# A change to a kernel

A Trainium2 kernel in raw Bass. Each change is traced through the code before it is run; then its result is given, and at the end why.

## The inputs

From the reference program:

~~~python
D_MODEL = 1024
BATCH = 1
SEQ = 256
DEPTH = 2
MIX_WIDTH = D_MODEL
LRU_WIDTH = MIX_WIDTH // 2
LRU_BLOCKS = 8
LRU_BLOCK_DIM = LRU_WIDTH // LRU_BLOCKS
CONV_WIDTH = 4
LRU_C = 8.0
N_HEADS = 8
HEAD_DIM = (MIX_WIDTH - LRU_WIDTH) // N_HEADS
N_KV = 2
Q_PER_KV = N_HEADS // N_KV
NSA_WIDTH = N_HEADS * HEAD_DIM
KV_WIDTH = N_KV * HEAD_DIM
N_BRANCHES = 3
CMP_BLOCK = 32
CMP_STRIDE = 16
SEL_BLOCK = 64
SEL_TOPN = 16
WINDOW = 512
Q_BLOCK = 128
FORCE_BONUS = 1e4
NEG = -1e30
PEER_HEADS = 8
PEER_KEYS = 128
PEER_TOPK = 16
PEER_KEY_DIM = 128
N_EXPERTS = PEER_KEYS * PEER_KEYS
PEER_CHUNK = 512
IN_SPLITS = (LRU_WIDTH, LRU_WIDTH, NSA_WIDTH, KV_WIDTH, KV_WIDTH, KV_WIDTH, KV_WIDTH, KV_WIDTH, KV_WIDTH, N_HEADS * N_BRANCHES)
IN_COLS = sum(IN_SPLITS)
ALPHA = (2 * DEPTH) ** 0.25
BETA = (8 * DEPTH) ** -0.25
LN_EPS = 1e-5
DEPTH_2 = 1
GRID_W = 64
CTX_LEN = 256
EPS = 1e-6
N_MOD = 6
MLA_V = 128
MLA_HEADS = D_MODEL // MLA_V
MLA_NOPE = 128
MLA_ROPE = 64
ROPE_BASE = 10000.0
def setup_inputs(seed=0):
    out = dict(first_inputs(seed))
    for name, value in second_inputs(seed + 1).items():
        if name != "x":
            out[name + "_2"] = value
    return out
def setup_inputs(seed=0):
    import zlib
    import numpy as np
    out = dict(_drawn_inputs(seed))
    spreads = {}
    factors = {'lru_ba': 8.0,
     'lru_bx': 7.646,
     'cmp_pos_k': 7.918,
     'cmpk_b1': 8.0,
     'cmpk_b2': 200.0,
     'cmpv_b1': 3.554,
     'gn_lru_g': 3.535,
     'gn_nsa_g': 3.478,
     'ctx_2': 3.578,
     'norm_mix_g_2': 8.0,
     'mla_q_norm_g_2': 8.0,
     'mla_kv_norm_g_2': 8.0,
     'hg_lb_logits_2': 4.856,
     'hg_norm_g_2': 6.984,
     'norm_ffn_g_2': 16.516,
     'b_router_2': 33.584,
     'b_gate_up_2': 64.0,
     'b_down_2': 200.0,
     'final_norm_g_2': 27.806}
    for name, (base, spread) in spreads.items():
        noise = np.random.default_rng([zlib.crc32(name.encode()), seed]).standard_normal(out[name].shape)
        drawn = base * np.exp(spread * noise) if base else spread * noise
        out[name] = jnp.asarray(drawn.astype(out[name].dtype))
    for name, factor in factors.items():
        out[name] = (out[name] * factor).astype(out[name].dtype)
    return out
~~~

## The kernel

This version passes the check below. Parts that the changes do not touch are left out, as marked.

~~~python
from contextlib import ExitStack
import numpy as np
import concourse.bass as bass
from concourse import mybir
F32 = mybir.dt.float32
BF16 = mybir.dt.bfloat16
F32R = mybir.dt.float32r
U32 = mybir.dt.uint32
I32 = mybir.dt.int32
ALU = mybir.AluOpType
ACT = mybir.ActivationFunctionType
AX = mybir.AxisListType
MUL, ADD, SUB, MAX, MIN, EQ = ALU.mult, ALU.add, ALU.subtract, ALU.max, ALU.min, ALU.is_equal
ALPHA = 4.0 ** 0.25
NSLOT = 3
PIECE = 4096
HALF = PIECE // 2
HELD = 64
# ... lines 19 to 24 stand in the diff
EXTRA = 15
LEVELS = [64, 32, 16, 8, 4, 2, 1]
C_ID, C_ONE, C_IOTA, C_I16, C_PERM, C_VAL, C_E5, C_E6, C_CB, C_MF, C_MB, C_COS, C_SIN = (
    0, 128, 256, 384, 400, 528, 529, 530, 531, 771, 1027, 1283, 1539)
NC_COLS = 1795
# ... lines 30 to 32 left out
NP_COLS = 1939
(Q_NMG, Q_QNG, Q_KVG, Q_LBL, Q_HGN, Q_NFG, Q_BR, Q_WR, Q_FNG) = (
    0, 8, 14, 16, 48, 49, 57, 89, 345)
NQ_COLS = 353
# ... lines 37 to 42 left out
        assert key not in self if self.counting else self[key] == (sem, n), key
# ... lines 44 to 46 left out
        self.sem, self.at, self.e, self.n, self.known = sem, at, None, 0, {}
    def begin(self, e):
        self.e, self.n, self.known = e, 0, {}
    def wait_ge(self, sem, n):
        if n > self.known.get(sem, 0):
            self.known[sem] = n
            if self.e is not None:
                self.e.wait_ge(sem, n)
    def settle(self, lag):
        self.wait_ge(self.sem, self.n - lag)
    def mark(self, *key):
        self.at.put(key if len(key) > 1 else key[0], self.sem, self.n)
class Tensor(Engine):
# ... lines 60 to 65 left out
    def mm(self, o, pairs):
        n = len(pairs)
        for i, (l, r) in enumerate(pairs):
            self.one(o, l, r, i == 0, i == n - 1, i == n - 1)
# ... lines 70 to 74 left out
class Scalar(Engine):
    def act(self, o, i, f, bias=None, scale=1.0, acc=None):
        self.settle(0)
        kw = {}
        if bias is not None:
            kw["bias"] = bias
        if acc is not None:
            kw["accum_out"] = acc
        if self.e is not None:
            self.e.activation(o, i, f, scale=scale, **kw).then_inc(self.sem, 1)
        self.n += 1
class Vector(Engine):
    def tt(self, o, a, b, op, lag=0):
        self.settle(lag)
        if self.e is not None:
            self.e.tensor_tensor(o, a, b, op).then_inc(self.sem, 1)
        self.n += 1
    def ts(self, o, a, s1, s2, o1, o2, lag=0):
        self.settle(lag)
        if self.e is not None and o2 is None:
            self.e.tensor_scalar(o, a, s1, None, o1).then_inc(self.sem, 1)
        elif self.e is not None:
            self.e.tensor_scalar(o, a, s1, s2, o1, o2).then_inc(self.sem, 1)
        self.n += 1
    def stt(self, o, a, s, b, o1, o2, lag=0):
        self.settle(lag)
        if self.e is not None:
            self.e.scalar_tensor_tensor(out=o, in0=a, scalar=s, in1=b, op0=o1, op1=o2).then_inc(self.sem, 1)
        self.n += 1
    def cp(self, o, i, lag=0):
# ... lines 105 to 113 left out
    def recip(self, o, i, lag=0):
        self.settle(lag)
        if self.e is not None:
            self.e.reciprocal(o, i).then_inc(self.sem, 1)
        self.n += 1
    def memset(self, o, v, lag=0):
# ... lines 120 to 123 left out
    def scan(self, o, a, b, v, o1, o2, lag=0):
# ... lines 125 to 128 left out
    def bn_stats(self, o, i, lag=0):
# ... lines 130 to 133 left out
    def bn_aggr(self, o, i, lag=0):
# ... lines 135 to 138 left out
    def max8(self, o, i, lag=0):
# ... lines 140 to 143 left out
    def find8(self, o, v, i, lag=0):
# ... lines 145 to 148 left out
    def drop8(self, o, v, i, by, lag=0):
# ... lines 150 to 153 left out
    def where(self, o, mask, i, lag=0):
# ... lines 155 to 162 left out
class Slots:
    def __init__(self, bufs, at):
        self.bufs, self.at, self.place = list(bufs), at, {}
        self.restart()
    def restart(self):
        self.n, self.tenant = 0, [None] * len(self.bufs)
    def follow(self, other, first):
        self.n, self.tenant = 0, other.tenant[first:first + len(self.bufs)]
    def take(self, *key):
        i = self.n % len(self.bufs)
        self.n += 1
        before, self.tenant[i], self.place[key] = self.tenant[i], key, i
        return self.bufs[i], self.at["back", before] if before else (None, 0)
    def of(self, *key):
        return self.bufs[self.place[key]] if key in self.place else self.bufs[0]
    def back(self, q, *key):
        self.at.put(("back", key), q.sem, q.n)
class Ring:
    def __init__(self, places, at):
        self.places, self.at, self.place = list(places), at, {}
        self.restart(len(places))
    def restart(self, first):
        self.tenant = [None] * (2 * len(self.places))
        self.in_turn(range(first))
    def in_turn(self, places):
        self.n, self.turns = 0, [2 * p + h for p in places for h in range(2)]
    def take(self, cols, *key):
        wide = cols > HALF
        if wide and self.n % 2:
            self.n += 1
        i = self.turns[self.n % len(self.turns)]
        self.n += 1 + wide
        before = [k for k in self.tenant[i:i + 1 + wide] if k]
        self.tenant[i:i + 1 + wide] = [key] * (1 + wide)
        self.place[key] = i
        return i, [self.at["back", k] for k in before]
    def half(self, i):
        return self.places[i // 2][:, i % 2 * HALF:]
    def of(self, *key):
        return self.half(self.place.get(key, 0))
# ... lines 203 to 205 left out
    def back(self, q, *key):
        self.at.put(("back", key), q.sem, q.n)
def bc(ap, axis, n):
    ap = ap.unsqueeze(axis)
    shape = list(ap.shape)
    shape[axis] = n
    return ap.broadcast_to(shape)
def build(nc, d, out):
    with ExitStack() as ctx:
        def sb(name, cols, dt=F32):
            return ctx.enter_context(nc.sbuf_tensor(name, [128, cols], dt))
        def sem(name):
            return ctx.enter_context(nc.semaphore(name))
        at = Marks()
        P = Tensor(sem("pe_steps"), at)
        V = Vector(sem("dve_steps"), at)
        A = Scalar(sem("act_steps"), at)
        G = Vector(sem("pool_steps"), at)
        S = Sync(None, at)
        with nc.sbuf_tensor("ring", [128, NSLOT * PIECE], F32) as ring_t:
# ... lines 226 to 228 left out
        xT_t = sb("xT", 2048)
        cst = sb("cst", NC_COLS)
        pp = sb("pp", NP_COLS)
        mq = sb("mq", 64)
        mod_t = sb("mod", 96)
        sc_t = sb("sc", 256)
        mod = mod_t[:, :].rearrange("p (j v) -> p j v", v=2)
        sc = sc_t[:, :].rearrange("p (c r) -> p c r", r=32)
        ARENA = (212800 - 4 * (NSLOT * PIECE + 4096 + NC_COLS + NP_COLS + 416)) // 4 // 8 * 8
        with nc.sbuf_tensor("arena", [128, ARENA], F32) as arena:
# ... lines 239 to 242 left out
        bank = [ctx.enter_context(nc.psum_tensor(f"bank{i}", [128, 512], F32)) for i in range(8)]
        x3 = xtok[:, :].rearrange("p (t n) -> p t n", t=2)
        xT = xT_t[:, :].rearrange("p (c t) -> p c t", c=8)
# ... lines 246 to 256 left out
        ones = cst[:, C_ONE:C_ONE + 128]
        iota = cst[:, C_IOTA:C_IOTA + 128]
        def par(c, n=1):
            return pp[:, c:c + n]
        ring = Ring([ring_t[:, i * PIECE:(i + 1) * PIECE] for i in range(NSLOT)], at)
        s_ring = [sem(f"ring{i}_landed") for i in range(2 * NSLOT)]
        fills = [0] * (2 * NSLOT)
        banks = Slots(bank, at)
# ... lines 265 to 268 left out
        def load(src, cols, *key):
            i, before = ring.take(cols, *key)
            load_at(i, before, src, cols, *key)
        def load_at(i, before, src, cols, *key):
            fills[i] += 1
            for s, n in before:
                S.wait_ge(s, n)
            S.dma(ring.half(i)[:, 0:cols], src, s_ring[i])
            at.put(("landed", key), s_ring[i], 16 * fills[i])
        def once(dst, src, *key):
            name = "_".join(str(k) for k in key)
            if name not in s_landed:
                s_landed[name] = sem(f"{name}_landed")
            S.dma(dst, src, s_landed[name])
            at.put(("landed", key), s_landed[name], 16)
        def end_stage(q, name, *stage):
            q.mark("end", name, *stage)
        def after_stage(q, *stage):
            for name in "PVAG":
                q.wait_ge(*at[("end", name, *stage)])
        def to_xT_pe(src3, tk, bufs, *key):
            for a in (0, 4):
                b, (s, n) = bufs.take("xT", a, tk, *key)
                P.wait_ge(s, n)
                P.wait_ge(*at[("ln out", tk, *key)])
                for j in range(4):
                    P.tr(b[:, j * 128:j * 128 + 128], src3[:, tk, (a + j) * 128:(a + j) * 128 + 128], ident)
                P.mark("xT turned", a, tk, *key)
        def to_xT_act(tk, bufs, *key):
            for a in (0, 4):
                b = bufs.of("xT", a, tk, *key)
                A.wait_ge(*at[("xT turned", a, tk, *key)])
# ... lines 301 to 311 stand in the diff
                form(t, 0)
                V.bn_stats(st[:, 2 * t, :], z[:, t, 0:512])
                form(t, 1)
                V.bn_stats(st[:, 2 * t + 1, :], z[:, t, 512:1024])
                V.bn_aggr(mv[:, t, 0:2], st[:, 2 * t:2 * t + 2, :])
                V.mark("ln var", t, *key)
                V.wait_ge(*at["landed", ln])
                gb = ring.of(*ln)
                V.stt(z[:, t, :], z[:, t, :], mv[:, t, 0:1], gb[:, 0:1024], SUB, MUL)
                V.wait_ge(*at[("ln std", t, *key)])
                V.recip(mv[:, t, 3:4], mv[:, t, 2:3], lag=1)
                V.stt(dst[:, t, :], z[:, t, :], mv[:, t, 3:4], gb[:, 1024:2048], MUL, ADD)
                V.mark("ln out", t, *key)
            ring.back(V, *ln)
# ... lines 326 to 362 left out
        def mix_first(q, l, *names):
            if l == 0:
                for k in names:
                    q.wait_ge(*at["landed", (k,)])
        def sp_mixing(l):
# ... lines 368 to 370 left out
            if l:
                S.wait_ge(*at["routed", l - 1])
# ... lines 373 to 391 left out
        def pe_mod_turn(j):
            b, (s, n) = banks.take("modT", j)
            P.wait_ge(s, n)
            P.wait_ge(*at["mod rows", j])
            P.tr(b[:, 0:128], mod_rows[j % 2], ident)
            P.mark("mod turned", j)
        def pe_mod(j):
# ... lines 399 to 402 left out
            P.wait_ge(*at["landed", ("w_mod", j)])
# ... lines 404 to 411 left out
        def dve_mod_turn(j):
            b = banks.of("modT", j)
            V.wait_ge(*at["mod turned", j])
# ... lines 415 to 417 left out
        def dve_mod(j):
            if j % 6:
                dve_mod_turn(j - 1)
            V.wait_ge(*at["mod", j])
# ... lines 422 to 424 left out
        def act_silu(l):
            if l == 0:
                A.wait_ge(*at["landed", ("mq",)])
# ... lines 428 to 449 left out
        def pe_turns(l, i):
            tk, br = its[i]
            n_, nt = (15, 1) if br == 0 else (128, tk + 1)
# ... lines 453 to 462 left out
        def pe_compress(l, n_):
            b, (s, n) = banks.take("cmp", l, n_)
            P.wait_ge(s, n)
            P.wait_ge(*at["landed", ("cmp_w1", l, n_)])
# ... lines 467 to 471 left out
        def pe_compressed(l, n_):
# ... lines 473 to 475 left out
            P.wait_ge(*at["cmp gelu", l, n_])
# ... lines 477 to 500 left out
        def pe_in(l, j, half):
            P.wait_ge(*at["landed", ("w_inA", l, j)])
# ... lines 503 to 511 left out
        def pe_in_half(l, j, tk):
            P.wait_ge(*at["landed", ("w_inA", l, j)])
            w = ring.of("w_inA", l, j)[:, 0:PIECE].rearrange("p (c n) -> p c n", c=8)
            ts_ = slice(tk * 128, tk * 128 + 128)
# ... lines 516 to 528 left out
        def pe_tok(l):
            P.wait_ge(*at["landed", ("w_inB", l)])
# ... lines 531 to 554 left out
        def pe_project_out(l, k, tk, yT, *made):
            P.wait_ge(*at[made])
            P.wait_ge(*at["landed", ("w_out", l, k)])
# ... lines 558 to 565 left out
        def pe_mixing(l):
            mix_before(P, l)
            if l == 0:
                banks.restart()
                P.wait_ge(*at["landed", ("xT",)])
# ... lines 571 to 626 left out
            for tk in range(2):
                to_xT_pe(x3, tk, turn_banks, "mix", l)
                P.wait_ge(*at["xT got", 0, "mix", l])
                pe_query(l, tk, 0)
            end_stage(P, "P", "mix", l)
        def dve_softplus(l):
            lam = par(P_LAM, 4)
            V.wait_ge(*at["landed", ("pp", l)])
# ... lines 635 to 650 left out
        def dve_scores(l, i):
# ... lines 652 to 655 left out
            bias = cst[:, C_CB + tk * 120:C_CB + tk * 120 + 120].rearrange("p (h c) -> p h c", h=8) \
                if br == 0 else alibi[:, :, 256 - nk:256]
            V.wait_ge(*at["landed", ("alibi", l)])
# ... lines 659 to 742 left out
        def dve_recur(l):
            V.wait_ge(*at["root", l])
# ... lines 745 to 747 left out
        def dve_lru_out(l):
            V.wait_ge(*at["gelu", l])
# ... lines 750 to 768 left out
        def dve_mixing(l):
# ... lines 770 to 811 left out
            V.wait_ge(*at["lru rms", l])
# ... lines 813 to 825 left out
            V.wait_ge(*at["nsa rms", l])
# ... lines 827 to 837 left out
        def act_turns(l, i):
            tk, br = its[i]
            n_, nt = (15, 1) if br == 0 else (128, tk + 1)
# ... lines 841 to 880 left out
        def act_mixing(l):
            mix_before(A, l)
            A.wait_ge(*at["landed", ("pp", l)])
# ... lines 884 to 913 left out
            A.wait_ge(*at["lru sum", l])
# ... lines 915 to 933 left out
        H0 = top[0]
        H = ar3(HELD, 256)
# ... lines 936 to 968 left out
        p_mv = H[:, 61, 0:8].rearrange("p (a b) -> p a b", a=2)
# ... lines 970 to 980 left out
        first_at[0] = list(range(BEFORE, HELD))
# ... lines 982 to 988 left out
        def sp_u(l, c):
            if c % 2 == 0:
                load(d["peer_u"][l, c // 4][:, c % 4 * 1024:c % 4 * 1024 + 2048], 2048, "u", l, c // 2)
        def sp_v(l, c):
            if c % 2 == 0 and c < 128:
                load(d["peer_v"][l, c // 4][:, c % 4 * 1024:c % 4 * 1024 + 2048], 2048, "vt", l, c // 2)
        def sp_peer(l):
            for j in range(4):
                load(d["peer_wq"][l, j], 4096, "wq", l, j)
            for c in range(BEFORE + 2):
                sp_u(l, c)
            sp_v(l, 0)
            sp_v(l, 2)
            for c in range(128):
                for i in first_at[c]:
# ... lines 1004 to 1009 stand in the diff
            if c >= 2:
                P.wait_ge(*at["gelu", l, c - 2])
            if c in turn:
                P.wait_ge(*at["u split", l, c])
                hi, lo = u_hi[turn[c] % 2], u_low(l, c)
                P.mm(bU[c % 2][:, 0:256], [(w[:, dc, :], x[:, dc, :]) for dc in range(8)
                                           for w, x in ((hi, xhi), (hi, xlo), (lo, xhi))])
            else:
                w = u_of(l, c)
                P.mm(bU[c % 2][:, 0:256], [(w[:, dc, :], xT[:, dc, :]) for dc in range(8)])
# ... lines 1020 to 1022 left out
        def pe_build(l, n):
# ... lines 1024 to 1027 left out
            for i in range(16):
                P.mm(bG[n % 2][:, i * 32:i * 32 + 32], [(ah[:, i, :], bh[:, k, i, :]) for k in range(3)])
            P.mark("built", l, n)
        def pe_stage2(l, c):
            (ph, pl), vh_, vl = pt[c % 3], v_hi[c % 3], v_low(l, c)
            P.wait_ge(*at["p split", l, c])
            P.wait_ge(*at["v split", l, c])
            for tk in range(2):
                for dh in range(2):
                    ts_, ds_ = slice(tk * 128, tk * 128 + 128), slice(dh * 512, dh * 512 + 512)
# ... lines 1038 to 1045 left out
        def pe_query(l, j, tk=None):
            P.wait_ge(*at["landed", ("wq", l, j)])
            w = ring.of("wq", l, j)[:, 0:PIECE].rearrange("p (c n) -> p c n", c=8)
            t0, t1 = (0, 256) if tk is None else (tk * 128, tk * 128 + 128)
# ... lines 1050 to 1062 left out
        def pe_peer(l):
# ... lines 1064 to 1066 left out
            for j in range(4):
                if j >= 2:
                    pe_query(l, j)
                for tk in range(2):
# ... lines 1071 to 1073 left out
                    for k in range(4):
                        P.mm(b[:, k * 128:k * 128 + 128], [(pq[j % 2][:, k, tk * 128:tk * 128 + 128], sk[:, k % 2, :])])
                    P.mark("key", l, j, tk)
            P.mark("routed", l)
            P.wait_ge(*at["x split", l])
# ... lines 1079 to 1090 left out
                    pe_stage1(l, c)
                pe_build(l, n)
            for c in range(128):
                for n in build_at.get(c, ()):
                    pe_build(l, n)
# ... lines 1096 to 1106 stand in the diff
        def dve_top16(jobs):
            for k, (s, v, i, w) in enumerate(jobs):
                V.max8(v[:, 0:8], s, lag=min(k, 1))
            for s, v, i, w in jobs:
                V.find8(i[:, 0:8], v[:, 0:8], s, lag=1)
# ... lines 1112 to 1117 left out
        def dve_choose(l, j):
            s = ps_[j]
            hs = slice(2 * j, 2 * j + 2)
            V.wait_ge(*at["key scores", l, j])
            for tk in range(2):
# ... lines 1123 to 1126 left out
                V.tt(cand, bc(sv[:, tk, hs, 0, :], 3, 16), bc(sv[:, tk, hs, 1, :], 2, 16), ADD)
# ... lines 1128 to 1142 left out
        def dve_keys_hot(l, n):
            t0 = n % 16 * 16
# ... lines 1145 to 1149 left out
        def dve_gates_hot(l, n):
            t0, q = n % 16 * 16, n // 16
# ... lines 1152 to 1158 left out
        def dve_gate(l, n):
            q, t0 = n // 16, n % 16 * 16
            V.wait_ge(*at["gelu", l, 32 * q + 31])
# ... lines 1162 to 1192 left out
        def dve_peer(l):
# ... lines 1194 to 1218 left out
            V.mark("gates split", l)
# ... lines 1220 to 1231 left out
            for c in range(128):
# ... lines 1233 to 1236 left out
                for n in gates_at.get(c, ()):
                    dve_gates_hot(l, n)
                if c < 126:
                    dve_split_p(l, c + 2)
                    dve_split_v(l, c + 2)
# ... lines 1242 to 1248 stand in the diff
            if c >= ROUTED:
                A.wait_ge(*at["gates split", l])
            if c >= HELD:
                A.wait_ge(*at["p split", l, c - HELD])
            A.act(H[:, c % HELD, :], bU[c % 2][:, 0:256], ACT.Gelu_apprx_tanh)
            A.mark("gelu", l, c)
        def act_split_u(l, c):
            if c not in turn:
                return
            A.wait_ge(*at["landed", ("u", l, c // 2)])
            if turn[c] >= 2:
                A.wait_ge(*at["up", l, parted[turn[c] - 2]])
            A.act(u_hi[turn[c] % 2], u_of(l, c), ACT.Copy)
            A.mark("u high", l, c)
        def act_split_p(l, c):
# ... lines 1264 to 1266 left out
            A.act(pt[c % 3][0], H[:, c % HELD, :], ACT.Copy)
            A.mark("p high", l, c)
        def act_split_v(l, c):
            A.wait_ge(*at["landed", ("vt", l, c // 2)])
# ... lines 1271 to 1274 left out
        def act_peer(l):
# ... lines 1276 to 1312 left out
            for c in range(128):
                for i in first_at[c]:
                    act_stage1(l, i)
                    if i + 2 < 128:
                        act_split_u(l, i + 2)
# ... lines 1318 to 1324 stand in the diff
            G.cp(keys16, iota)
            G.mark("keys listed", l)
# ... lines 1327 to 1332 stand in the diff
            a = keep[0]
# ... lines 1334 to 1340 stand in the diff
        ym = ar3(8, 256)
        hT = ar3(8, 512)
        mark_r = top[0]
        x_rstd = ar(512)
        mark0 = top[0]
        x_sq = [ar3(8, 256) for _ in range(2)]
        cT = ar3(8, 256)
        top[0] = mark0
# ... lines 1349 to 1351 left out
        kr = ar(512)
# ... lines 1353 to 1356 left out
        ckv = ar3(2, 512)
        sq6 = ar3(6, 256)
        sqk = va[:, 0, :].rearrange("p (c t) -> p c t", c=2)
        sw = kp_(512)
# ... lines 1361 to 1409 left out
        def pe_task(kind, k, ct):
            P.wait_ge(*at["landed", ("w_hg", kind, k)])
# ... lines 1412 to 1415 left out
            if kind == "v":
                P.mm(b[:, :], [(hT[:, dc, cs], w[:, dc, :]) for dc in range(8)])
            else:
                cols = 512 if kind == "f" else 256
                P.mm(b[:, 0:cols], [(w[:, dc, cs], hT[:, dc, 0:cols]) for dc in range(8)])
# ... lines 1421 to 1423 left out
        def act_task(kind, k, ct):
            b = banks.of(kind, k, ct)
            A.wait_ge(*at["hg", kind, k, ct])
            if kind == "f":
# ... lines 1428 to 1431 left out
                A.act(fb[k % 2][:, :, ct, :], b[:, :].rearrange("p (s t) -> p s t", s=2), ACT.Copy)
            elif kind == "v":
                A.act(vh[:, ct, :], b[:, :], ACT.Copy)
            else:
                if kind == "q" and k:
                    A.wait_ge(*at["unit weighed", 1])
                if kind in ("ga", "gb") and k:
                    A.wait_ge(*at["half", 0])
# ... lines 1440 to 1452 stand in the diff
            for j in range(2):
                load(d["w_qb_n"][j], 3072, "w_qb_n", j)
# ... lines 1455 to 1460 stand in the diff
            once(hm, d["hmask"].rearrange("r p (l t) -> p r l t", l=8), "hmask")
            for u, (hh, r) in enumerate(units):
                for task in before_keys[u] + in_levels[u]:
                    sp_task(*task)
                if r:
                    for task in in_readout[hh]:
                        sp_task(*task)
            for j in range(2):
                load(d["w_o2"][j], 4096, "w_o2", j)
        def pe_rms(sq, n_, *key):
            b, (s, n) = banks.take("rms", *key)
            P.wait_ge(s, n)
            P.wait_ge(*at["squares", *key])
            P.mm(b[:, 0:n_], [(ones, sq[:, i, :]) for i in range(sq.shape[1])])
            P.mark("rms sum", *key)
        def pe_project(n_ct, n_, ndc, rhs, *key):
            P.wait_ge(*at[("landed", key)])
            w = ring.of(*key)[:, 0:ndc * n_ct * 128].rearrange("p (c n) -> p c n", c=ndc)
            for ct in range(n_ct):
                b, (s, n) = banks.take("proj", ct, *key)
                P.wait_ge(s, n)
                P.mm(b[:, 0:n_], [(w[:, dc, ct * 128:ct * 128 + 128], rhs[:, dc, 0:n_]) for dc in range(ndc)])
                P.mark("proj", ct, *key)
            ring.back(P, *key)
# ... lines 1485 to 1489 left out
        def pe_qk(i):
            h, tk = i // 2, i % 2
            ts_ = slice(tk * 128, tk * 128 + 128)
            b, (s, n) = banks.take("qk", i)
            P.wait_ge(s, n)
            P.mm(b[:, :], [(qn[:, h, ts_], kn[:, h, :]), (qr[:, h, ts_], kr)])
            P.mark("qk", i)
        def pe_av(h):
# ... lines 1498 to 1500 left out
            P.mm(b[:, 0:256], [(va[:, k, h * 128:h * 128 + 128], pT[h % 2][:, k, :]) for k in range(4)])
            P.mark("av", h)
        def pe_pairs(u, lv):
# ... lines 1504 to 1510 left out
            for u0 in (0, 4):
                b, (s, n) = banks.take("pairs", u, lv, u0)
                P.wait_ge(s, n)
                for i in range(u0, u0 + 4):
                    us = slice(i * 128, i * 128 + 128)
# ... lines 1516 to 1531 stand in the diff
                    pe_rms(sq6, 256, "q")
                    pe_rms(sqk, 512, "kv")
            P.wait_ge(*at["landed", ("w_kvb",)])
            P.wait_ge(*at["ckv"])
            w = ring.of("w_kvb")[:, 0:PIECE].rearrange("p (v c n) -> p v c n", v=2, c=2)
            for h in range(8):
                b, (s, n) = banks.take("kn", h)
                P.wait_ge(s, n)
                P.mm(b[:, :], [(w[:, 0, c, h * 128:h * 128 + 128], ckv[:, c, :]) for c in range(2)])
                P.mark("kn", h)
            for k in range(4):
                for hf in range(2):
                    b, (s, n) = banks.take("va", k, hf)
                    P.wait_ge(s, n)
                    P.mm(b[:, :], [(ckv[:, c, k * 128:k * 128 + 128], w[:, 1, c, hf * 512:hf * 512 + 512])
# ... lines 1547 to 1551 left out
            for j in range(2):
                pe_project(4, 256, 6, qin, "w_qb_n", j)
# ... lines 1554 to 1577 left out
            for u, (hh, r) in enumerate(units):
# ... lines 1579 to 1616 left out
                if r:
# ... lines 1618 to 1620 left out
                    for c0 in (0, 2):
                        b, (s, n) = banks.take("read rms", hh, c0)
                        P.wait_ge(s, n)
                        P.wait_ge(*at["read squares", hh])
# ... lines 1625 to 1627 left out
            for c in range(8):
                j, ct = c // 4, c % 4
                P.wait_ge(*at["landed", ("w_o2", j)])
# ... lines 1631 to 1653 left out
        def dve_rms(dst, *key):
            V.wait_ge(*at["rms root", *key])
            V.recip(dst, dst)
# ... lines 1657 to 1690 left out
        def dve_keep(u, lv):
            r = units[u][1]
            V.wait_ge(*at["landed", ("hmask",)])
            V.wait_ge(*at["att cleared", u])
            for u0 in (0, 4):
                V.wait_ge(*at["pairs", u, lv, u0])
                V.where(att[:, u0:u0 + 4, :], bc(hm[:, r, lv, :].bitcast(U32), 1, 4),
                        banks.of("pairs", u, lv, u0)[:, :].rearrange("p (u t) -> p u t", u=4))
                banks.back(V, "pairs", u, lv, u0)
            V.mark("kept", u, lv)
# ... lines 1701 to 1708 stand in the diff
            V.tt(lb[:, 2, :, :], l1, lb[:, 0, :, :], SUB)
            V.mark("lb logits")
            V.wait_ge(*at["lb exp"])
            V.tt(lb[:, 2, :, :], lb[:, 1, :, :], lb[:, 2, :, :], ADD)
# ... lines 1713 to 1727 stand in the diff
            V.mark("squares", "q")
            V.tt(sqk, ckv, ckv, MUL)
            V.mark("squares", "kv")
            dve_rms(rq, "q")
            dve_rms(x_rstd, "kv")
            V.tt(qin, qin, bc(rq, 1, 6), MUL)
            for c in range(6):
                V.ts(qin[:, c, :], qin[:, c, :], par(Q_QNG + c), None, MUL, None)
            V.mark("qin")
            V.tt(ckv, ckv, bc(x_rstd, 1, 2), MUL)
            for c in range(2):
                V.ts(ckv[:, c, :], ckv[:, c, :], par(Q_KVG + c), None, MUL, None)
            V.mark("ckv")
# ... lines 1741 to 1774 left out
            for u, (hh, r) in enumerate(units):
# ... lines 1776 to 1836 left out
                if r:
# ... lines 1838 to 1841 left out
                    V.wait_ge(*at["read root", hh])
# ... lines 1843 to 1849 left out
            for j in range(2):
                for ct in range(4):
                    c = 4 * j + ct
                    V.wait_ge(*at["proj", ct, "w_o2", j])
# ... lines 1854 to 1858 left out
        def act_rms(dst, n_, cnt, *key):
            A.wait_ge(*at["rms sum", *key])
            A.act(dst, banks.of("rms", *key)[:, 0:n_], ACT.Sqrt, scale=1.0 / cnt, bias=eps6)
            A.mark("rms root", *key)
            banks.back(A, "rms", *key)
        def act_project(dsts, f, n_, *key):
            for ct, dst in enumerate(dsts):
                A.wait_ge(*at[("proj", ct, *key)])
                A.act(dst, banks.of("proj", ct, *key)[:, 0:n_], f)
                banks.back(A, "proj", ct, *key)
        def act_exp_p(i):
# ... lines 1870 to 1873 left out
            A.act(pb[i % 3], banks.of("qk", i)[:, :], ACT.Exp, bias=a_st[:, c + 1:c + 2], scale=SC, acc=a_st[:, c + 2:c + 3])
# ... lines 1875 to 1878 left out
            A.act(Eb[lv % 2], Eb[lv % 2], ACT.Exp)
            A.mark("level exp", u, lv)
        def act_mixer():
            after_stage(A, "peer", 1)
            A.wait_ge(*at["landed", ("qq",)])
# ... lines 1884 to 1903 stand in the diff
                if j == 0:
                    act_rms(rq, 256, 768, "q")
                    act_rms(x_rstd, 512, 256, "kv")
            for h in range(8):
                A.wait_ge(*at["kn", h])
                A.act(kn[:, h, :], banks.of("kn", h)[:, :], ACT.Copy)
                banks.back(A, "kn", h)
            for j in range(2):
                act_project([qn[:, 4 * j + ct, :] for ct in range(4)], ACT.Copy, 256, "w_qb_n", j)
            act_project([qrs[:, ct, :] for ct in range(4)], ACT.Copy, 256, "w_qb_r")
# ... lines 1914 to 1925 left out
            for u, (hh, r) in enumerate(units):
# ... lines 1927 to 1958 left out
                if r:
# ... lines 1960 to 1964 left out
                    for c0 in (0, 2):
                        A.wait_ge(*at["read rms", hh, c0])
                        A.act(rs_[:, c0:c0 + 2, :], banks.of("read rms", hh, c0)[:, :].rearrange("p (c t) -> p c t", c=2),
                              ACT.Sqrt, scale=1.0 / 128, bias=eps6)
                        banks.back(A, "read rms", hh, c0)
                    A.mark("read root", hh)
            end_stage(A, "A", "mixer")
        def pool_level(u, lv):
# ... lines 1973 to 1979 left out
            G.wait_ge(*at["ends", u])
            if lv >= 2:
                G.wait_ge(*at["pairs", u, lv - 2, 4])
            G.tt(e3[:, :, x], ref, c3[:, :, x], SUB)
            G.tt(e3[:, :, y], c3[:, :, y], ref, SUB)
# ... lines 1985 to 1995 stand in the diff
                if u:
                    G.wait_ge(*at["unit read", u - 1])
                    G.wait_ge(*at["unit out", u - 1])
                G.memset(att, 0.0)
                G.mark("att cleared", u)
                for lv in range(7):
                    pool_level(u, lv)
            end_stage(G, "G", "mixer")
# ... lines 2004 to 2066 left out
        def sp_moe():
# ... lines 2068 to 2071 left out
            S.wait_ge(*at["half", 1])
# ... lines 2073 to 2080 left out
            S.wait_ge(*at["further"])
# ... lines 2082 to 2091 left out
            for tk in range(2):
                S.wait_ge(*at["out ready", tk])
                S.dma(out[tk * 128:tk * 128 + 128, :], m[:, tk, :], s_out)
            S.wait_ge(s_out, 32)
# ... lines 2096 to 2113 left out
        def pe_gather(a, n, i, *key):
            ws = slice(a * SLOTS, (a + n) * SLOTS)
            w_ = n * SLOTS
            for dc in range(0, 8, 2):
                b, (s, n_) = e_banks.take("x", dc, *key)
                P.wait_ge(s, n_)
# ... lines 2120 to 2124 left out
        def pe_up(j, i, k, *gathered):
            x = xe[i]
            for v in range(2):
                b, (s, n) = e_banks.take("gate up", j, v)
                P.wait_ge(s, n)
                P.wait_ge(*at["landed", ("b_gu",)])
# ... lines 2131 to 2134 left out
                for h in range(2):
                    P.wait_ge(*at["landed", ("w_gu", j, v, h)])
# ... lines 2137 to 2156 left out
        def pe_down(j):
# ... lines 2158 to 2160 left out
            for hf in range(2):
                P.wait_ge(*at["landed", ("w_dn", j, hf)])
# ... lines 2163 to 2207 left out
        def pe_bias(tk, g):
            P.wait_ge(*at["bias scaled"])
# ... lines 2210 to 2213 left out
        def pe_moe():
# ... lines 2215 to 2221 left out
            for dc in range(8):
                P.wait_ge(*at["h2", dc])
# ... lines 2224 to 2298 left out
        def dve_down(j):
# ... lines 2300 to 2303 left out
            if j == 0:
                V.wait_ge(*at["gate row got"])
# ... lines 2306 to 2360 left out
        def dve_moe():
# ... lines 2362 to 2399 left out
            for j in range(33):
# ... lines 2401 to 2409 left out
                if j == 1:
# ... lines 2411 to 2415 left out
                    V.wait_ge(*at["landed", ("b_dn",)])
# ... lines 2417 to 2429 left out
            V.wait_ge(*at["norm row got"])
            for tk in range(2):
                V.wait_ge(*at["row squares", tk])
                V.tt(y_sum[:, 4 + tk:5 + tk], y_sum[:, 2 * tk:2 * tk + 1], y_sum[:, 2 * tk + 1:2 * tk + 2], ADD)
                V.mark("row sum", tk)
                V.wait_ge(*at["row root", tk])
# ... lines 2436 to 2440 left out
        def act_gather(a, n, i, *key):
            ws = slice(a * SLOTS, (a + n) * SLOTS)
            w_ = n * SLOTS
            for dc in range(0, 8, 2):
                b = e_banks.of("x", dc, *key)
                A.wait_ge(*at[("x", dc, *key)])
# ... lines 2447 to 2469 left out
        def act_moe():
# ... lines 2471 to 2521 left out
            for tk in range(2):
                A.wait_ge(*at["row sum", tk])
                A.act(y_sum[:, 6 + tk:7 + tk], y_sum[:, 4 + tk:5 + tk], ACT.Sqrt, scale=1.0 / 1024, bias=eps6)
                A.mark("row root", tk)
        def pool_gates(j):
            if 2 <= j < 33:
                G.wait_ge(*at["gates turned", j - 2])
            if j == 32:
                G.wait_ge(*at["further"])
# ... lines 2531 to 2537 left out
        def pool_moe():
            after_stage(G, "mixer")
            G.wait_ge(*at["gates"])
# ... lines 2541 to 2580 left out
        at.counting = False
# ... lines 2582 to 2616 left out
    for tk in range(2):
# ... lines 2618 to 2644 left out
def _layout(x):
# ... lines 2646 to 2657 left out
    pp = np.zeros((2, 128, NP_COLS), np.float32)
# ... lines 2659 to 2732 left out
~~~

## The check

Each version is built for the chip and then run in the instruction-level simulator with its race detector on. The run must end, and the outputs must be finite and agree with the reference within bounds. A version can fail by a data race, a semaphore race, a deadlock, NaN or inf, wrong values, a read of memory that it has not written, or a refusal by the build. The simulator fills memory that was never written with NaN and refuses most reads of bytes that still belong to an earlier tile.

## Change 1, to the kernel above

~~~diff
--- before.py
+++ after.py
@@ -19,6 +19,7 @@
 TURNED = 24
 BEFORE = 62
 ROUTED = 48
+AHEAD = 110
 SPLIT = 10752
 FREE = 1 << 20
 SLOTS = 64
@@ -301,11 +302,13 @@
                 A.act(xT[:, a:a + 4, tk * 128:tk * 128 + 128], b[:, :].rearrange("p (k t) -> p k t", k=4), ACT.Copy)
                 bufs.back(A, "xT", a, tk, *key)
             A.mark("xT got", tk, *key)
+        def ln_std_act(mv, t, *key):
+            A.wait_ge(*at[("ln var", t, *key)])
+            A.act(mv[:, t, 2:3], mv[:, t, 1:2], ACT.Sqrt, bias=cst[:, C_E5:C_E5 + 1])
+            A.mark("ln std", t, *key)
         def layer_norm_act(mv, bufs, *key):
             for t in range(2):
-                A.wait_ge(*at[("ln var", t, *key)])
-                A.act(mv[:, t, 2:3], mv[:, t, 1:2], ACT.Sqrt, bias=cst[:, C_E5:C_E5 + 1])
-                A.mark("ln std", t, *key)
+                ln_std_act(mv, t, *key)
                 to_xT_act(t, bufs, *key)
         def layer_norm_dve(form, z, ln, st, mv, dst, *key):
             for t in range(2):
@@ -1004,6 +1007,8 @@
                     if i + 2 < 128:
                         sp_u(l, i + 2)
                 sp_v(l, c + 4)
+                if l and c == AHEAD:
+                    sp_context()
             load(d["ln"][l, 1].partition_broadcast(128), 2048, "ln2", l)
         def pe_stage1(l, c):
             P.wait_ge(*at["landed", ("u", l, c // 2)])
@@ -1096,11 +1101,15 @@
                 for i in first_at[c]:
                     pe_stage1(l, i)
                 pe_stage2(l, c)
+                if l and c == AHEAD + 4:
+                    pe_context_sum()
             banks.restart()
             banks.n = 4
-            for tk in range(2):
-                to_xT_pe(x3, tk, banks, "peer", l)
-                if l == 0:
+            if l:
+                pe_mixer_first()
+            else:
+                for tk in range(2):
+                    to_xT_pe(x3, tk, banks, "peer", l)
                     P.wait_ge(*at["xT got", 0, "peer", l])
                     pe_in_half(l + 1, 2 + tk, 0)
             end_stage(P, "P", "peer", l)
@@ -1242,7 +1251,11 @@
                 for i in first_at[c]:
                     if i + 2 < 128:
                         split_u(V, l, i + 2)
+                if l and c == AHEAD + 6:
+                    dve_context()
             layer_norm_dve(lambda tk, dh: dve_add_sum(l, tk, dh), pz, ("ln2", l), p_lst, p_mv, x3, "peer", l)
+            if l:
+                dve_mixer_first()
             end_stage(V, "V", "peer", l)
         def act_stage1(l, c):
             A.wait_ge(*at["up", l, c])
@@ -1318,7 +1331,12 @@
                 if c < 126:
                     act_split_p(l, c + 2)
                     act_split_v(l, c + 2)
-            layer_norm_act(p_mv, banks, "peer", l)
+                if l:
+                    act_context(c - AHEAD)
+            if l:
+                act_mixer_first()
+            else:
+                layer_norm_act(p_mv, banks, "peer", l)
             end_stage(A, "A", "peer", l)
         def pool_peer(l):
             after_stage(G, "mix", l)
@@ -1327,6 +1345,8 @@
             for c in parted:
                 if c < BEFORE + 2:
                     split_u(G, l, c)
+            if l:
+                pool_context()
             end_stage(G, "G", "peer", l)
         keep = [0]
         def kp_(n):
@@ -1334,7 +1354,7 @@
             keep[0] += n
             assert keep[0] <= 2048
             return xtok[:, a:a + n]
-        coef = kp_(40).rearrange("p (k c) -> p k c", k=5)
+        coef = sc_t[:, 0:24].rearrange("p (k c) -> p k c", k=3)
         lb = kp_(64).rearrange("p (k d h) -> p k d h", k=4, d=2)
         eps6 = cst[:, C_E6:C_E6 + 1]
         top[0] = 0
@@ -1440,13 +1460,118 @@
                 A.act({"q": qh, "ga": gA, "gb": gB}[kind][:, ct, :], b[:, 0:256], ACT.Copy)
             A.mark("hg got", kind, k, ct)
             banks.back(A, kind, k, ct)
+        mixer_free = (mark0 + 6144 - H0) // 256 + 1
+        def after_h(q):
+            q.wait_ge(*at["p split", 1, HELD + mixer_free])
+        def sp_context():
+            once(pp[:, 0:NQ_COLS], d["qq"], "qq")
+            after_h(S)
+            once(cT, d["ctxT"].rearrange("(c p) t -> p c t", p=128), "ctxT")
+        def act_context(i):
+            if i == 2:
+                after_h(A)
+                A.wait_ge(*at["landed", ("ctxT",)])
+                A.act(x_sq[1], cT, ACT.Square)
+                A.mark("squares", "c")
+            if i == 5:
+                A.wait_ge(*at["rms sum", "c"])
+                A.act(x_rstd[:, 256:512], bank[6][:, 0:256], ACT.Sqrt, scale=1.0 / 1024, bias=eps6)
+                A.mark("rms root", "c")
+            if 10 <= i < 14:
+                A.wait_ge(*at["c scaled"])
+                for c in (2 * (i - 10), 2 * (i - 10) + 1):
+                    A.act(hT[:, c, 256:512], x_sq[1][:, c, :], ACT.Identity, bias=mod[:, c, 1:2], scale=coef[:, 1, c:c + 1])
+            if i == 13:
+                A.mark("h ctx")
+        def pe_context_sum():
+            P.wait_ge(*at["squares", "c"])
+            P.wait_ge(*at["gelu", 1, 126])
+            P.mm(bank[6][:, 0:256], [(ones, x_sq[1][:, i, :]) for i in range(8)])
+            P.mark("rms sum", "c")
+        def dve_context():
+            V.wait_ge(*at["landed", ("qq",)])
+            for k, (g, j, v) in enumerate(((Q_NMG, 8, 0), (Q_NMG, 8, 1), (Q_NFG, 32, 0))):
+                V.stt(coef[:, k, :], mod[:, j:j + 8, v], 1.0, par(g, 8), ADD, MUL)
+            dve_rms(x_rstd[:, 256:512], "c")
+            V.mark("c rstd")
+        def pool_context():
+            after_h(G)
+            G.wait_ge(*at["landed", ("ctxT",)])
+            G.wait_ge(*at["c rstd"])
+            G.tt(x_sq[1], cT, bc(x_rstd[:, 256:512], 1, 8), MUL)
+            G.mark("c scaled")
+        def half_of(x, tk):
+            return x[:, :, tk * 128:tk * 128 + 128]
+        def pe_kv(ct, t0, n_):
+            P.wait_ge(*at["landed", ("w_kv",)])
+            w = ring.of("w_kv")[:, 0:3072].rearrange("p (c n) -> p c n", c=8)
+            P.mm(banks.of("proj", ct, "w_kv")[:, t0:t0 + n_],
+                 [(w[:, dc, ct * 128:ct * 128 + 128], hT[:, dc, t0:t0 + n_]) for dc in range(8)])
+        def pe_x_sum(tk):
+            P.wait_ge(*at["squares", "x", tk])
+            P.mm(banks.of("rms", "x")[:, tk * 128:tk * 128 + 128], [(ones, half_of(x_sq[0], tk)[:, i, :]) for i in range(8)])
+            P.mark("rms sum", "x", tk)
+        def pe_mixer_first():
+            x_turns = Slots([bank[i] for i in (4, 0, 1, 2)], at)
+            banks.take("xT", 0, 0, "peer", 1)
+            for ct in (2, 0, 1):
+                banks.take("proj", ct, "w_kv")
+            for a, tk in ((4, 0), (0, 1), (4, 1)):
+                banks.take("xT", a, tk, "peer", 1)
+            banks.take("rms", "x")
+            P.wait_ge(*at["h ctx"])
+            pe_kv(0, 256, 256)
+            to_xT_pe(x3, 0, x_turns, "peer", 1)
+            pe_kv(1, 256, 256)
+            pe_x_sum(0)
+            to_xT_pe(x3, 1, x_turns, "peer", 1)
+            pe_kv(2, 256, 256)
+            pe_x_sum(1)
+            for tk in range(2):
+                P.wait_ge(*at["h lat", tk])
+                for ct in range(3):
+                    pe_kv(ct, tk * 128, 128)
+                    if tk:
+                        P.mark("proj", ct, "w_kv")
+            ring.back(P, "w_kv")
+        def dve_mixer_first():
+            for tk in range(2):
+                ts_ = slice(tk * 128, tk * 128 + 128)
+                V.wait_ge(*at["rms root", "x", tk])
+                V.recip(x_rstd[:, ts_], x_rstd[:, ts_])
+                V.wait_ge(*at["xT got", tk, "peer", 1])
+                for c in range(8):
+                    V.stt(x_sq[0][:, c, ts_], x_rstd[:, ts_], coef[:, 0, c:c + 1], xT[:, c, ts_], MUL, MUL, lag=c)
+                V.mark("x scaled", tk)
+        def act_mixer_first():
+            def root(tk):
+                ts_ = slice(tk * 128, tk * 128 + 128)
+                A.wait_ge(*at["rms sum", "x", tk])
+                A.act(x_rstd[:, ts_], banks.of("rms", "x")[:, ts_], ACT.Sqrt, scale=1.0 / 1024, bias=eps6)
+                A.mark("rms root", "x", tk)
+            def squares(tk):
+                to_xT_act(tk, banks, "peer", 1)
+                A.act(half_of(x_sq[0], tk), half_of(xT, tk), ACT.Square)
+                A.mark("squares", "x", tk)
+            def shifted(tk):
+                ts_ = slice(tk * 128, tk * 128 + 128)
+                A.wait_ge(*at["x scaled", tk])
+                for c in range(8):
+                    A.act(hT[:, c, ts_], x_sq[0][:, c, ts_], ACT.Identity, bias=mod[:, c, 0:1])
+                A.mark("h lat", tk)
+            ln_std_act(p_mv, 0, "peer", 1)
+            squares(0)
+            ln_std_act(p_mv, 1, "peer", 1)
+            root(0)
+            squares(1)
+            shifted(0)
+            root(1)
+            shifted(1)
+            banks.back(A, "rms", "x")
         def sp_mixer():
-            after_stage(S, "peer", 1)
-            once(pp[:, 0:NQ_COLS], d["qq"], "qq")
-            once(cT, d["ctxT"].rearrange("(c p) t -> p c t", p=128), "ctxT")
+            load(d["w_kv"], 3072, "w_kv")
             for j in range(2):
                 load(d["w_q"][j], 3072, "w_q", j)
-            load(d["w_kv"], 3072, "w_kv")
             for j in range(2):
                 load(d["w_hg"][10 + j], 4096, "w_gm", j)
             load(d["w_kvb"], 4096, "w_kvb")
@@ -1455,6 +1580,7 @@
             load(d["w_qb_r"], 3072, "w_qb_r")
             for task in f_tasks(0):
                 sp_task(*task)
+            after_stage(S, "peer", 1)
             sp_moe_early()
             for name in "PVAG":
                 S.wait_ge(*at["attended", name])
@@ -1516,16 +1642,9 @@
                     P.mm(b[:, (i - u0) * 128:(i - u0) * 128 + 128], [(ls[:, us], rs[:, us])])
                 P.mark("pairs", u, lv, u0)
         def pe_mixer():
-            banks.restart()
             after_stage(P, "peer", 1)
-            P.wait_ge(*at["landed", ("qq",)])
-            pe_rms(x_sq[0], 256, "x")
-            pe_rms(x_sq[1], 256, "c")
-            P.wait_ge(*at["h lat"])
-            P.wait_ge(*at["h ctx"])
             for j in range(2):
                 pe_project(3, 256, 8, hT, "w_q", j)
-            pe_project(3, 512, 8, hT, "w_kv")
             for j in range(2):
                 pe_project(4, 256, 8, hT, "w_gm", j)
                 if j == 0:
@@ -1701,8 +1820,6 @@
         def dve_mixer():
             after_stage(V, "peer", 1)
             V.wait_ge(*at["landed", ("qq",)])
-            for k, (g, j, v) in enumerate(((Q_NMG, 8, 0), (Q_NMG, 8, 1), (Q_NFG, 32, 0))):
-                V.stt(coef[:, k, :], mod[:, j:j + 8, v], 1.0, par(g, 8), ADD, MUL)
             l0, l1 = [pp[:, Q_LBL:Q_LBL + 32].rearrange("p (d e h) -> p d e h", d=2, e=2)[:, :, k, :] for k in (0, 1)]
             V.tt(lb[:, 0, :, :], l0, l1, MAX)
             V.tt(lb[:, 1, :, :], l0, lb[:, 0, :, :], SUB)
@@ -1713,15 +1830,6 @@
             V.recip(lb[:, 3, :, :], lb[:, 2, :, :])
             V.tt(lb[:, 0, :, :], lb[:, 1, :, :], lb[:, 3, :, :], MUL)
             V.ts(lb[:, 1, :, :], lb[:, 0, :, :], -1.0, 1.0, MUL, ADD)
-            V.tt(x_sq[0], xT, xT, MUL)
-            V.mark("squares", "x")
-            dve_rms(x_rstd[:, 0:256], "x")
-            dve_rms(x_rstd[:, 256:512], "c")
-            V.mark("x rstd")
-            V.tt(x_sq[0], xT, bc(x_rstd[:, 0:256], 1, 8), MUL)
-            for c in range(8):
-                V.ts(hT[:, c, 0:256], x_sq[0][:, c, :], coef[:, 0, c:c + 1], mod[:, c, 0:1], MUL, ADD)
-            V.mark("h lat")
             V.wait_ge(*at["q kv in"])
             V.memset(qr, 0.0)
             V.tt(sq6, qin, qin, MUL)
@@ -1884,20 +1992,9 @@
             A.wait_ge(*at["lb logits"])
             A.act(lb[:, 1:3, :, :], lb[:, 1:3, :, :], ACT.Exp)
             A.mark("lb exp")
-            A.wait_ge(*at["landed", ("ctxT",)])
-            A.act(x_sq[1], cT, ACT.Square)
-            A.mark("squares", "c")
-            act_rms(x_rstd[:, 0:256], 256, 1024, "x")
-            act_rms(x_rstd[:, 256:512], 256, 1024, "c")
-            A.wait_ge(*at["c scaled"])
-            A.wait_ge(*at["x rstd"])
-            for c in range(8):
-                A.act(hT[:, c, 256:512], x_sq[1][:, c, :], ACT.Identity, bias=mod[:, c, 1:2], scale=coef[:, 1, c:c + 1])
-            A.mark("h ctx")
-            A.wait_ge(*at["h lat"])
+            act_project([ckv[:, 0, :], ckv[:, 1, :], kr], ACT.Copy, 512, "w_kv")
             for j in range(2):
                 act_project([qin[:, 3 * j + ct, :] for ct in range(3)], ACT.Copy, 256, "w_q", j)
-            act_project([ckv[:, 0, :], ckv[:, 1, :], kr], ACT.Copy, 512, "w_kv")
             A.mark("q kv in")
             for j in range(2):
                 act_project([gsig[:, 4 * j + ct, :] for ct in range(4)], ACT.Sigmoid, 256, "w_gm", j)
@@ -1985,11 +2082,6 @@
             G.mark("level diff", u, lv)
         def pool_mixer():
             after_stage(G, "peer", 1)
-            G.wait_ge(*at["landed", ("qq",)])
-            G.wait_ge(*at["landed", ("ctxT",)])
-            G.wait_ge(*at["x rstd"])
-            G.tt(x_sq[1], cT, bc(x_rstd[:, 256:512], 1, 8), MUL)
-            G.mark("c scaled")
             end_stage_name(G, "G")
             after_attention(G)
             for u, (hh, r) in enumerate(units):
~~~

### Trace

1. Hunks in order.
- `AHEAD = 110` is a new constant.
- `ln_std_act` is split out of `layer_norm_act` with the same body.
- `sp_peer` calls `sp_context` at l=1, c=110.
- `pe_peer` calls `pe_context_sum` at c=114, and after the loop `pe_mixer_first` at l=1.
- `dve_peer` calls `dve_context` at c=116, then `dve_mixer_first` after the norm.
- `act_peer` calls `act_context(c - 110)`, then `act_mixer_first`.
- `pool_peer` calls `pool_context`.
- `coef` moves from `xtok` to `sc_t[:, 0:24]` with k=3.
- The new helpers touch cT, x_sq, x_rstd, hT, bank[6], and banks 4, 5, 6, 7, 0, 1, 2, 3.
- `sp_mixer` loads w_kv first and waits for the peer stage later.
- The mixer functions lose the moved work.

2. `ln_std_act`: both callers keep wait, Sqrt, mark. It closes.

3. `coef`: three rows of 8 make 24 columns, and sc_t has 256. The printed writer fills k = 0, 1, 2. x3 is still being written by the norm, so `xtok` could not hold coef this early. The last reader of sc is in left-out lines, but it belongs to the w_mod work of mixing. V enters peer after the mix stage, which orders its write behind those readers.

4. Does the context overlay H while H is live? The mixer arena starts at 0: ym 2048, hT 4096, x_rstd 512, so mark0 = 6656. x_sq is 4096 and cT 2048, so the end is 12800. `mixer_free` = (12800 − H0)//256 + 1, and `after_h` waits for "p split" of 64 + mixer_free. That covers every second-round slot below the end, since V marks the splits in c order. The value of H0 is in left-out lines.

5. Can A block itself at i = 2? A is then at c=112 and has issued `act_split_p(l, 114)`. The wait is on split 115 if H0 = 0 and on 114 or lower for H0 of 1 or more. Split 115 would need A's own "p high" at c=113, a cycle. H0 is not printed, so this stays possible and not shown.

6. Does the context chain run?
- S at c=110 has already issued `sp_v(l, 114)`, so split 114 has its data.
- A at 112 makes "squares" c.
- P at 114 waits for that and for "gelu" 126, then writes bank[6]. 126 is even, so bank 6 is `bU[0]` at its last use. No later stage-1 chunk uses that bank, since 127 is odd.
- A at 115 reads bank 6 after "rms sum".
- V at 116 waits for qq and "rms root".
- G waits for "c rstd", and A at 120 waits for "c scaled".
- Chunks 120 to 123 each write two c rows of hT, 8 in all, and "h ctx" is marked at i=13. No cycle appears here.

7. Bank names in `pe_mixer_first`: `banks` stands at n=4. The takes give xT(0,0) → 4, proj 2 → 5, proj 0 → 6, proj 1 → 7, xT(4,0) → 0, xT(0,1) → 1, xT(4,1) → 2, rms → 3. `x_turns` uses 4, 0, 1, 2 in the order (0,0), (4,0), (0,1), (4,1). Both tables agree. All tenants are fresh after `banks.restart()`, so no take returns a wait. Ordering against the peer's own PSUM use must come from other waits.

8. Which banks still hold peer results? Stage 2 runs over tk and dh with 512-column pieces, four accumulators. bU contains bank 6, and c % 2 picks between two banks; bG is another pair. The passing code sets `banks.n = 4` and puts tk 0's first turns on banks 4 and 5 after only "ln out" 0, so banks 4 and 5 cannot hold tk 1 results. The four accumulators fit banks 0 to 3, with tk 1 on two of them including 3 in either natural numbering. Their declaration is left out, but eight banks less bU and bG leaves four, and this start at 4 agrees.

9. Transposes against those accumulators: tk 0 writes banks 4 and 0 after "ln out" 0. In either numbering bank 0 belongs to tk 0, already read by V. tk 1 writes banks 1 and 2 after "ln out" 1, when V has read everything. Both close.

10. The rms bank: is bank 3 free when `pe_x_sum(0)` writes it? P's sequence is "h ctx", `pe_kv(0, 256, 256)`, `to_xT_pe(x3, 0, ...)` with "ln out" 0, `pe_kv(1, 256, 256)`, `pe_x_sum(0)`, and only then `to_xT_pe(x3, 1, ...)` with "ln out" 1. `pe_x_sum(0)` waits for `at["squares", "x", 0]`. A marks that inside `squares(0)`, after `ln_std_act(p_mv, 0, ...)` and before `ln_std_act(p_mv, 1, ...)`. A has therefore waited for "ln var" 0 and "xT turned" for tk 0, nothing about tk 1.

11. V meanwhile: after `V.mark("ln out", 0)` it goes to t=1 and runs `form(1, 0)`, bn_stats, `form(1, 1)`. `form` is `dve_add_sum(l, tk, dh)`, which takes the tk 1 sums out of PSUM. P's `mm` into bank 3, columns 0:128, is ordered after "ln out" 0 only. Nothing P or A has waited for by then covers V's `form(1, 1)`. The Trainium skill's PSUM page says a TensorE write beside a VectorE read in one bank and quadrant is a collision, even at other columns. Here the bytes overlap as well.

12. Could P's own order help? P's earlier stage-2 writes are behind it, but V's read is on another engine. `root(0)` does come after "ln var" 1 on A, yet it reads the sum rather than permitting the write. The suspicion stands.

13. Second half of bank 3: `pe_x_sum(1)` waits for "squares" x 1, and A's `root(0)` precedes `squares(1)` with `settle(0)`. A's read is finished, so this closes.

14. `dve_mixer_first`: recip follows "rms root". The first stt has lag 0 and the later ones lag c, all behind the recip. hT rows are written by A after "x scaled" and read by P after "h lat". These close.

15. `sp_mixer`: w_kv comes first in the ring and its load waits for earlier holders. `act_project` on "w_kv" waits for the marks made at tk=1, when all 512 columns exist.

16. Weighing: the unguarded write to bank 3 during V's tk 1 read is unordered on every schedule, given the accumulator placement of step 8. The self-wait of step 5 depends on an unprinted offset and ranks below. The forecast is that the race detector reports P's rms sum against V's read of the last accumulator.

Verdict before the run: it fails with a data race (chance of passing: 23 in 100).

### Result

The version failed with a data race.

~~~text
PsumBankConflict: PSUM bank conflict (core 0): PE WRITE(bank3) and the earlier DVE READ(bank3) both use PSUM bank 3, partitions 0-31, and nothing orders them: the earlier instruction is DVE instruction #2482 and engine PE is only synchronized with DVE instructions through #2479.
Prior Instruction I-29436 : DVE TensorScalarPtr wait:S[dve_steps]>=2481 out=[dt.float32@arena_set+16192:[[32664, 128], [1, 512]]] in=[dt.float32@xtok_set+1536:[[2048, 128], [1, 512]], 1.4142135623730951, dt.float32@bank3_set:[[512, 128], [1, 512]]] op0=AluOpType.mult reverse0=False op1=AluOpType.add reverse1=False apply_transpose=False is_tensor_scalar_addr=False is_scalar_tensor_tensor=True is_tensor_tensor_scan=False negate_second_output=False  update:S[dve_steps]++1
Current Instruction I-19194 :  PE Matmult wait:S[act_steps]>=1215 out=[dt.float32@bank3_set:[[512, 128], [1, 128]]] in=[dt.float32@arena_set+6656:[[32664, 128], [1, 128]], dt.float32@cst_set+128:[[1795, 128], [1, 128]]] start_tensor_calc=True stop_tensor_calc=False tile_size=(128, 128) tile_position=(0, 0) 
~~~

## Trying a fix

Steps 10 and 11 found this fault. DVE instruction #2482 is their `form(1, 1)`, reading bank3 into `arena_set+16192`. PE knows DVE only through #2479, "ln out" 0, and `act_steps>=1215` is "squares" x 0. `pe_x_sum(0)` needs "ln var" 1, which follows that read and needs no later PE work.

~~~diff
--- before.py
+++ after.py
@@ -1524,4 +1524,5 @@
             to_xT_pe(x3, 0, x_turns, "peer", 1)
             pe_kv(1, 256, 256)
+            P.wait_ge(*at["ln var", 1, "peer", 1])
             pe_x_sum(0)
             to_xT_pe(x3, 1, x_turns, "peer", 1)
~~~

"ln var" 1 is marked after both tk 1 reads, so the write into bank 3 follows them. V reaches that mark without "ln std" 1 and without P's sum, so the new wait closes no cycle. The second sum follows in P's order. The risk is a fault hidden behind this one, in the early `w_kv` projection, the ring order or the moved `coef`; the traced chains there close, so a pass is likely. Chance of passing: 80 in 100.

The patched version passed the check.

The pass confirms that ordering the first sum behind "ln var" 1 is enough; the patched version was not run on a chip. The patch cures the fault. The awaited mark also covers the last `bn_stats` and `bn_aggr`, slightly more than the read. It gives up the overlap of `pe_x_sum(0)` with V's tk 1 reads. P's next work, the tk 1 turns, already waited for "ln out" 1.

## Why change 1 failed

The deciding rule is the Trainium skill's on PSUM: a TensorE write and a VectorE read of one bank and quadrant at once collide. Before the change, `after_stage(P, "peer", 1)` stood ahead of `pe_rms`, so V's reads were finished.

On a chip (not run) an overlap raises the error and may spoil data. Even without overlap in time, an early write would destroy columns 0:128 of the unread tk 1 sum. Nothing in the code excludes that.

The trace in hindsight. The trace's forecast was right, and steps 10 and 11 decided it. The message's `arena_set+6656` confirms step 4's mark0.

Step 5's doubt, a wait on split 115 if H0 = 0, did not occur: the first run got past it, and the patched version leaves those lines alone and passes. Step 8 inferred the accumulators' banks, whose declaration is left out; the message confirms bank 3 for tk 1. Step 6 took bank 6 as `bU[0]` and step 3 placed the last use of sc in mixing, and the lines that would show either are left out; the patched version keeps both and passes.

To carry over. When new early work takes PSUM banks by position while another engine still drains accumulators, map each take to its bank and check that the writer's waits cover that bank's last read, not merely the first half's.
